# A change to a kernel

A Trainium2 kernel in Tile for eight cores. Each change is traced through the code before it is run; then its result is given, and at the end why.

## The inputs

From the reference program:

~~~python
D_MODEL = 1024
BATCH = 1
SEQ = 256
DEPTH = 2
GRID_W = 64
CTX_LEN = 256
MLA_HEADS = 8
MLA_NOPE = 64
MLA_ROPE = 32
MLA_V = 64
MLA_Q_LORA = 256
MLA_KV_LORA = 128
MLA_SCALE = (MLA_NOPE + MLA_ROPE) ** -0.5
NA_HEADS = 4
NA_HEAD_DIM = 64
NA_WIN_R = 8
NA_WIN_C = 16
NA_COL_BLOCK = 16
NA_KEY_COLS = 32
NA_SCALE = NA_HEAD_DIM ** -0.5
FT_GROUPS = 4
FT_GROUP_DIM = 64
N_EXPERTS = 16
N_GROUPS = 4
EXPERTS_PER_GROUP = N_EXPERTS // N_GROUPS
TOP_K = 2
EXPERT_FF = 256
ROPE_THETA = 10000.0
NORM_EPS = 1e-6
Q_BLOCK = 128
NEG_INF = -1e30
N_BRANCH = 3
MLA_WIDTH = MLA_HEADS * MLA_V
NA_WIDTH = NA_HEADS * NA_HEAD_DIM
FT_WIDTH = FT_GROUPS * FT_GROUP_DIM
IN_SPLITS = (MLA_Q_LORA, MLA_KV_LORA, MLA_ROPE, NA_WIDTH, NA_WIDTH, NA_WIDTH, FT_WIDTH)
IN_WIDTH = sum(IN_SPLITS)
kernel_name = 'hybrid_mla_natten_fnet_groupmoe_block'
_drawn_inputs = setup_float32
def setup_float32(seed: int = 0) -> dict:
    key = jax.random.key(0)
    ks = jax.random.split(key, 32)
    cnt = [0]
    def nrm(shape, scale):
        k = ks[cnt[0]]
        cnt[0] += 1
        return jax.random.normal(k, shape, jnp.float32) * scale
    D = D_MODEL
    L = DEPTH
    return {
        'x': nrm((BATCH, SEQ, D), 1.0),
        'c': nrm((BATCH, D), 1.0),
        'ctx': nrm((BATCH, CTX_LEN, D), 1.0),
        'c_ctx': nrm((D,), 1.0),
        'w_ada': nrm((L, D, 6 * D), 0.5 * D ** -0.5),
        'b_ada': nrm((L, 6 * D), 0.02),
        'norm1_g': 1.0 + nrm((L, D), 0.05),
        'norm2_g': 1.0 + nrm((L, D), 0.05),
        'w_in': nrm((L, D, IN_WIDTH), D ** -0.5),
        'q_norm_g': 1.0 + nrm((L, MLA_Q_LORA), 0.05),
        'w_q_up': nrm((L, MLA_Q_LORA, MLA_HEADS * (MLA_NOPE + MLA_ROPE)), MLA_Q_LORA ** -0.5),
        'kv_norm_g': 1.0 + nrm((L, MLA_KV_LORA), 0.05),
        'w_kv_up': nrm((L, MLA_KV_LORA, MLA_HEADS * (MLA_NOPE + MLA_V)), MLA_KV_LORA ** -0.5),
        'na_rpb': nrm((L, NA_HEADS, 2 * NA_WIN_R - 1, 2 * NA_WIN_C - 1), 0.1),
        'w_gate': nrm((L, D, N_BRANCH * D), D ** -0.5),
        'b_gate': nrm((L, N_BRANCH * D), 0.02),
        'w_br_mla': nrm((L, MLA_WIDTH, D), MLA_WIDTH ** -0.5),
        'w_br_na': nrm((L, NA_WIDTH, D), NA_WIDTH ** -0.5),
        'w_br_ft': nrm((L, FT_WIDTH, D), FT_WIDTH ** -0.5),
        'w_out': nrm((L, D, D), D ** -0.5),
        'router_w': nrm((D, N_EXPERTS), D ** -0.5),
        'router_bias': nrm((N_EXPERTS,), 0.01),
        'w_e_gate': nrm((L, N_EXPERTS, D, EXPERT_FF), D ** -0.5),
        'w_e_up': nrm((L, N_EXPERTS, D, EXPERT_FF), D ** -0.5),
        'w_e_down': nrm((L, N_EXPERTS, EXPERT_FF, D), EXPERT_FF ** -0.5),
        'final_norm_g': 1.0 + nrm((D,), 0.05),
    }
def setup_float32(seed=0):
    import zlib
    import numpy as np
    out = dict(_drawn_inputs(seed))
    spreads = {}
    factors = {'q_norm_g': 6.754, 'kv_norm_g': 8.0, 'na_rpb': 8.0, 'b_gate': 5.925}
    for name, (base, spread) in spreads.items():
        noise = np.random.default_rng([zlib.crc32(name.encode()), seed]).standard_normal(out[name].shape)
        drawn = base * np.exp(spread * noise) if base else spread * noise
        out[name] = jnp.asarray(drawn.astype(out[name].dtype))
    for name, factor in factors.items():
        out[name] = (out[name] * factor).astype(out[name].dtype)
    return out
def setup_inputs():
    return {k: jnp.asarray(v).astype(jnp.bfloat16) for k, v in setup_float32(0).items()}
~~~

## The kernel

This version passes the check below. Parts that the changes do not touch are left out, as marked.

~~~python
import math
import numpy as np
import ml_dtypes
import concourse.bass as bass
from concourse import mybir
BF = mybir.dt.bfloat16
F16 = mybir.dt.float16
F32 = mybir.dt.float32
ALU = mybir.AluOpType
ACT = mybir.ActivationFunctionType
AX = mybir.AxisListType
GROUPS = [list(range(8))]
# ... lines 13 to 19 stand in the diff
        "ctx": (None, ALL, None),
        "w_e_gate": (None, ALL, None, None),
        "w_e_up": (None, ALL, None, None),
        "w_e_down": (None, ALL, None, None),
    }
def _consts():
# ... lines 26 to 68 left out
        for e in range(2):
            sel[r, 2 * r + e, e, :] = 0.5
# ... lines 71 to 79 stand in the diff
    nc = tc.nc
# ... lines 81 to 86 stand in the diff
    pf = np.zeros((128, 400), np.float32)
    pf[:, 0:128] = C["ident"]
    pf[:, 128:256] = C["pair64"]
    pf[:, 256:384] = C["pair32"]
    pf[0:64, 384:400] = C["prio"]
    h["pf"] = nc.inline_tensor(pf, name="c_pf")
# ... lines 93 to 101 stand in the diff
            dbg(nc, name, ap)
    with (
        tc.sbuf_pool(name="cst", bufs=1) as cp,
# ... lines 105 to 111 left out
    ):
        def PS(name="mm"):
            return pb.tile([128, 512], F32, tag="mm", name=name)
        def PSS(name="sm"):
            return psm.tile([128, 512], F32, tag="sm", name=name)
# ... lines 117 to 119 left out
        gcnt = [0]
        def gate_on(ap2):
# ... lines 122 to 127 stand in the diff
        wada = {}
        def load_ada(l, part):
            if l not in wada:
                wada[l] = (wp.tile([128, 8, 768], BF, name=f"wada{l}", tag="we" if l else "wada"), wp.tile([1, 768], BF, name=f"bada{l}", tag="bada"))
            w, b = wada[l]
            wv = ins["w_ada"][l].rearrange("(k p) c -> p k c", p=128)
            if part == 0:
                for kk in range(0, 8, 4):
                    SP.dma_start(out=w[:, kk:kk + 4, 0:256], in_=wv[:, kk:kk + 4, bass.ds(pid * 256, 256)])
                SP.dma_start(out=b[:, 0:256], in_=ins["b_ada"][l:l + 1, bass.ds(pid * 256, 256)])
            else:
                SP.dma_start(out=w[:, :, 256:768], in_=wv[:, :, bass.ds(pid * 512 + 2048, 512)])
                SP.dma_start(out=b[:, 256:768], in_=ins["b_ada"][l:l + 1, bass.ds(pid * 512 + 2048, 512)])
# ... lines 141 to 144 left out
        load_ada(0, 0)
        bT = ap_.tile([128, 2], BF, name="badaT")
        S.dma_start(out=bT[:], in_=ins["b_ada"][0, bass.ds(pid * 256, 256)].rearrange("(k p) -> p k", p=128))
# ... lines 148 to 154 stand in the diff
        ident, prio = kpf[:, 0:128], kpf[0:64, 384:400]
        pair = {64: kpf[:, 128:256], 32: kpf[:, 256:384]}
        half_t = cp.tile([128, 2], F32, name="nhalf")
# ... lines 158 to 166 left out
        S.activation(out=th[:], in_=cc_[:], func=ACT.Tanh, scale=0.5)
        sc2 = ap_.tile([128, 8, 2], F32, name="sc_2")
        V.scalar_tensor_tensor(out=sc2[:], in0=th[:], scalar=1.0, in1=cc_[:], op0=ALU.add, op1=ALU.mult)
        V.tensor_scalar(out=sc2[:], in0=sc2[:], scalar1=0.5, scalar2=None, op0=ALU.mult)
        V.tensor_copy(scs[:, :, 0:2], sc2[:])
        V.tensor_tensor(out=scs[:, :, 32:34], in0=sc2[:], in1=scs[:, :, 0:2], op=ALU.subtract)
        sc4 = ap_.tile([128, 8, 4], BF, name="sc4")
        V.tensor_copy(sc4[:, :, 0:2], sc2[:])
        V.tensor_tensor(out=sc4[:, :, 2:4], in0=sc2[:], in1=sc4[:, :, 0:2], op=ALU.subtract)
# ... lines 176 to 178 left out
        def mod_part(l, c0, n, dst):
            w, b = wada[l]
            ps = PS("modps")
            for k in range(8):
                T.matmul(ps[0:64, :n], scs[:, k, :], w[:, k, c0:c0 + n], start=(k == 0), stop=False)
            T.matmul(ps[0:64, :n], onesb[:], b[:, c0:c0 + n], start=False, stop=True)
# ... lines 185 to 216 stand in the diff
            for q in range(4):
# ... lines 218 to 232 stand in the diff
        def gvec(ap1d, C_, NT, nm):
            W = 1024 // C_
            t = ap_.tile([128, W], BF, name=nm, tag=nm)
            src = bass.AP(ap1d.tensor, ap1d.offset, [[W, C_], [0, NT], [1, W]])
# ... lines 237 to 248 stand in the diff
            SP.dma_start(out=qg[:, 2:3], in_=ins["kv_norm_g"][l, :].rearrange("(t p) -> p t", p=128))
            if mid is not None:
                mid()
            qu = wp.tile([128, 2, 8, 128], BF, name=f"qu{l}", tag="qu")
            for t_ in range(2):
                SP.dma_start(out=qu[:, t_, :, 0:96], in_=ins["w_q_up"][l, t_ * 128:t_ * 128 + 128, :].rearrange("p (h e) -> p h e", h=8))
            W["qu"] = qu
            ku = wp.tile([128, 8, 2, 64], BF, name=f"ku{l}", tag="ku")
# ... lines 257 to 277 stand in the diff
                gv = ins["w_gate"][l].rearrange("(k p) c -> p k c", p=128)
                for b in range(3):
                    SP.dma_start(out=wg[:, :, b, :], in_=gv[:, :, bass.ds(pid * 128 + b * 1024, 128)])
                W["wg"] = wg
                bg = wp.tile([128, 3], BF, name=f"bg{l}", tag="bg")
                SP.dma_start(out=bg[:], in_=ins["b_gate"][l].rearrange("(b x) -> x b", b=3)[bass.ds(pid * 128, 128), :])
                W["bg0"] = bg
                return
            wb = wp.tile([128, 8, 128], BF, name=f"wb{l}", tag="wb")
            SP.dma_start(out=wb[0:64, :, :], in_=ins["w_br_mla"][l, :, bass.ds(pid * 128, 128)].rearrange("(h p) c -> p h c", p=64))
            SP.dma_start(out=wb[64:128, 0:4, :], in_=ins["w_br_na"][l, :, bass.ds(pid * 128, 128)].rearrange("(h p) c -> p h c", p=64))
            SP.dma_start(out=wb[64:128, 4:8, :], in_=ins["w_br_ft"][l, :, bass.ds(pid * 128, 128)].rearrange("(h p) c -> p h c", p=64))
            W["wb"] = wb
        def prep_b(l, W, pin):
# ... lines 292 to 312 stand in the diff
        mrT = ap_.tile([128, 8, 2, 2], F32, name="mrT")
        mpA0 = ap_.tile([128, 2, 2], F32, name="mpT")
        mps = PSS("mpsT")
# ... lines 316 to 320 left out
        V.tensor_tensor(out=mpA0[:], in0=mpv[:, :, 0], in1=bT[:].unsqueeze(2).to_broadcast([128, 2, 2]), op=ALU.add)
        V.tensor_tensor(out=mpA0[:], in0=mpv[:, :, 1], in1=mpA0[:], op=ALU.add)
        with tc.collective(replica_groups=GROUPS, shared_outs=[mrT[:]], sems=1) as cc:
            inc = cc.remote_dma_broadcast_einops(mrT[:], mpA0[:], remote_sem=cc.sems[0], repeat="R p h f -> S p R h f")
            cc.wait_inc(cc.sems[0], inc, acquire=[mrT[:]])
# ... lines 326 to 329 left out
        for l in range(2):
            SP.dma_start(out=zt[l * 15:(l + 1) * 15, 64:95], in_=rpf[l, bass.ds(pid // 2, 1)].rearrange("o d c -> (o d) c"))
        def hold0():
            gate_on(mpA0[0:1, 1, 0:2])
# ... lines 334 to 340 stand in the diff
        for l in range(2):
            t = cp.tile([48, 7, 64], BF, name=f"nab{l}")
            src = bass.AP(rpad[:].tensor, rpad[:].offset + l * 1920 + 4 * 128 + 16, [[1, 48], [128, 7], [1, 64]])
            SP.dma_start(out=t[:], in_=src)
            nabm.append(t)
# ... lines 346 to 354 stand in the diff
        SP.dma_start(out=sel[:], in_=h["sel"][bass.ds(pid, 1)].rearrange("o p e c -> (o p) e c"))
        rw = cp.tile([128, 8, 16], BF, name="k_rw")
# ... lines 357 to 367 stand in the diff
            S.activation(out=sq[:, :width], in_=src_ap, func=ACT.Square, accum_out=ss[:])
            ps = PSS("rs")
            T.matmul(ps[:, 0:1], pair[NT], ss[:], start=True, stop=True)
            ms = rp.tile([128, 1], F32, name="ms")
# ... lines 372 to 380 left out
        def transpose_dk(src, NT, width):
            ps = PS("tp")
# ... lines 383 to 393 left out
        def bcast(shape, dt, src, pattern, nm, alltoall=False):
            dst = ap_.tile(shape, dt, name=nm, tag={"r3": "r16", "ro": "r16"}.get(nm.split("_")[0], nm.split("_")[0]))
            with tc.collective(replica_groups=GROUPS, shared_outs=[dst[:]], sems=1) as cc:
                kw = {"rearrange" if alltoall else "repeat": pattern}
                inc = cc.remote_dma_broadcast_einops(dst[:], src, remote_sem=cc.sems[0], **kw)
                cc.wait_inc(cc.sems[0], inc, acquire=[dst[:]])
            return dst
        Xcur = xb
        for l in range(2):
            full = l == 0
            W = Ws[l]
            TT = 512 if full else 256
            r = rstd_of(Xcur[:], 64, 512, f"a{l}")
            nlc = 2 if full else 1
            if l == 0:
                hh = ap_.tile([128, 512], F32, name="hh")
                V.tensor_scalar(out=hh[:], in0=xb[:], scalar1=r[:], scalar2=None, op0=ALU.mult)
                ps = transpose_dk(hh, 64, 512)
# ... lines 412 to 424 left out
            if dbg is not None:
                hdb = ap_.tile([128, 512], F32, name="hdb", tag="r2")
                S.copy(hdb[:], hTf)
# ... lines 428 to 443 stand in the diff
                for dk in range(8):
                    for src in ((hiv, lov) if use_lo else (h16,)):
                        last = dk == 7 and (src is lov or not use_lo)
                        T.matmul(ps_ap, wcols(dk), src[:, dk, :], start=first, stop=last)
                        first = False
# ... lines 449 to 456 left out
            V.tensor_tensor(out=lg_[:], in0=lv, in1=W["qg"][:].unsqueeze(2).to_broadcast([128, 3, 64]), op=ALU.mult)
            sq = ap_.tile([128, 192], F32, name="lsq")
            S.activation(out=sq[:], in_=lat[:, 0:192], func=ACT.Square)
            lhi = rp.tile([128, 192], BF, name="lhi")
            llo = rp.tile([128, 192], BF, name="llo")
            lgf = lg_[:].rearrange("p a t -> p (a t)")
            S.copy(lhi[:], lgf)
# ... lines 464 to 473 stand in the diff
                T.matmul(po[:, 0:1], sq[:, 0:64], inv_n[:, 0:1], start=True, stop=False)
                T.matmul(po[:, 0:1], sq[:, 64:128], inv_n[:, 0:1], start=False, stop=True)
                T.matmul(po[:, 1:2], sq[:, 128:192], inv_n[:, 1:2], start=True, stop=True)
            ms = rp.tile([128, 2], F32, name="lms")
            V.tensor_scalar(out=ms[:], in0=rps[:, 0:2], scalar1=EPS, scalar2=None, op0=ALU.add)
            rt = rp.tile([128, 2], F32, name="lrt")
            G.tensor_tensor(out=rt[:], in0=ms[:], in1=half_t[:], op=ALU.pow)
# ... lines 481 to 486 stand in the diff
            qps = PS("qps")
            for hd in range(8):
                for t_ in range(2):
# ... lines 490 to 510 left out
            G.tensor_tensor(out=kt[64:128, 0, :], in0=kt[64:128, 0, :], in1=kt[64:128, 1, :], op=ALU.add)
            ktb = rp.tile([128, 2, 64], BF, name="ktb")
            G.tensor_copy(ktb[64:128, 0, :], kt[64:128, 0, :])
# ... lines 514 to 539 stand in the diff
            if not full:
# ... lines 541 to 568 stand in the diff
            if not full:
                G.memset(o1[0:64, 256:384], 0.0)
            def keys(prange, c0, lcs):
                a = r1v[prange, c0 // 32:c0 // 32 + 2]
                return a if lcs == 2 else a[:, 1]
            pcnt = [0]
            def softmax(sp, n):
                nm_ = rp.tile([128, 1], F32, name="nmax")
                V.tensor_reduce(out=nm_[:], in_=sp[:, :n], op=ALU.max, axis=AX.X, negate=True)
                P = rp.tile([128, 512], F16, name="P")
                sm = rp.tile([128, 1], F32, name="psum_")
# ... lines 580 to 586 stand in the diff
            def mla_scores(side, qi):
                ncols = 512 if side == 0 else 256
                sp = PS("sps")
                qs = lambda c0: r1v[:, c0 // 32 + side, 4 * qi:4 * qi + 4, :].rearrange("p r t -> p (r t)")
                kk = lambda c0: keys(slice(0, 128), c0, 2 if side == 0 else 1)
# ... lines 592 to 595 left out
            def na_scores(side):
                ncols = 512 if side == 0 else 256
                sp = PS("sps")
                qn = naq[:, side].rearrange("p r j -> p (r j)")
                if side == 0:
# ... lines 601 to 608 stand in the diff
                tpv = tp[:, 0:256].bitcast(F16)
                for k in range(n // 128):
                    T.transpose(tpv[:, k * 128:k * 128 + 128], Pn[:, k * 128:k * 128 + 128], ident16)
                V.tensor_copy(dst, tpv[:, :n].rearrange("p (k q) -> p k q", q=128))
            def pv(PT, side, p0, nq, ocol):
                op_ = PS("ops")
                nk = 4 if side == 0 else 2
                for k in range(nk):
                    lc, rh = (k // 2, k % 2) if side == 0 else (1, k)
                    T.matmul(op_[p0:p0 + 64, 0:nq], vt[:, lc, rh, p0:p0 + 64], PT[:, k, :], start=(k == 0), stop=(k == nk - 1))
                S.copy(o1[p0:p0 + 64, ocol:ocol + nq], op_[p0:p0 + 64, 0:nq])
            def mla_out(side, Pns):
                ncols = 512 if side == 0 else 256
                PT = ap_.tile([128, 4, 256], F16, name="PT")
                for qi in range(2):
                    p_T(Pns[qi], ncols, PT[:, 0:ncols // 128, qi * 128:qi * 128 + 128])
                pv(PT, side, 0, 256, side * 256)
            def na_out(side, Pn):
                ncols = 512 if side == 0 else 256
                PT = ap_.tile([128, 4, 128], F16, name="PTn")
                p_T(Pn, ncols, PT[:, 0:ncols // 128, :])
                pv(PT, side, 64, 128, side * 128)
# ... lines 631 to 637 stand in the diff
            def ft_b(uc):
                fo = PS("fo")
                i_ = 0
                for t_ in range(2):
                    for cs in range(2):
# ... lines 643 to 676 stand in the diff
                for hd in range(4):
                    T.matmul(mbv[:, half], W["wb"][64:128, hd, :], r2[64:128, 2 * hd + half, 0:nlc * 128], start=(hd == 0), stop=(hd == 3))
# ... lines 679 to 689 left out
            NT = 64 if full else 32
            mdt = BF if full else F16
            ms_ = ap_.tile([128, 8, nhl, NT], mdt, name=f"ms_{l}", tag="ms")
            uv = u[:, 0, :TT].rearrange("p (l r j) -> p r l j", l=nlc, r=8)
            msv = ms_[:].rearrange("p r h (l j) -> p r h l j", l=nlc)
            if full:
# ... lines 696 to 698 left out
                for lc in range(2):
                    V.tensor_tensor(out=msv[:, :, 1, lc], in0=uv[:, :, lc], in1=msv[:, :, 0, lc], op=ALU.subtract)
            else:
# ... lines 702 to 713 stand in the diff
            for k in range(8):
                for hl in range(nhl):
# ... lines 716 to 718 left out
            if full:
                Xp = xb[:]
# ... lines 721 to 727 stand in the diff
            hh2 = normmod(X1[:], modB[l][:, 1, :], modB[l][:, 2, :], NT, WD, r)
            h2hi, h2lo = hilo(transpose_dk(hh2, NT, WD), NT)
            r3 = bcast([128, 8, 8, NT], BF, h2hi, "R p k f -> S p R k f", f"r3_{l}")
            lg = PSS("lg")
            for dk in range(8):
                T.matmul(lg[0:NT, 0:16], h2hi[:, dk, :], rw[:, dk, :], start=(dk == 0), stop=False)
                T.matmul(lg[0:NT, 0:16], h2lo[:, dk, :], rw[:, dk, :], start=False, stop=(dk == 7))
# ... lines 735 to 742 stand in the diff
                for w_, pp in ((0, p1), (1, p2)):
# ... lines 744 to 754 stand in the diff
            S.activation(out=th_, in_=lg[0:NT, 0:16], func=ACT.Tanh, scale=0.5)
# ... lines 756 to 777 left out
            msel = sm_t(16, "msel")
# ... lines 779 to 798 left out
            g16 = ap_.tile([16, NT], F16, name=f"g16_{l}", tag="g16")
# ... lines 800 to 805 stand in the diff
                T.matmul(gp[:, :TT], sel[:, e, :], rg[:].rearrange("p r t -> p (r t)"), start=True, stop=True)
                S.copy(gb[:, e, :], gp[:, :TT])
# ... lines 808 to 820 left out
            nt = TT // 128
            mo = ap_.tile([128, CH, nt, WD], BF, name=f"mo_{l}", tag="r2")
            hv = hid[:].rearrange("p k (t x) -> p k t x", x=128)
# ... lines 824 to 833 stand in the diff
                moh = mo[:, n2 * cpw:n2 * cpw + cpw]
                with tc.collective(replica_groups=GROUPS, shared_outs=[rsh], shared_ins=[moh], sems=1) as cc:
# ... lines 836 to 841 stand in the diff
            D(f"X2_{l}", X2[:])
# ... lines 843 to 846 left out
        V.scalar_tensor_tensor(out=ot[:], in0=Xcur[:], scalar=r[:], in1=fg[:], op0=ALU.mult, op1=ALU.mult)
        ro = bcast([128, 8, 256], BF, ot[:], "R p f -> S p R f", "ro")
        ov = out[0].rearrange("(r j) (c n) -> c j r n", r=8, c=4)
        for cq in range(4):
            SP.dma_start(out=ov[cq], in_=ro[cq * 32:cq * 32 + 32])
~~~

## The check

Each version is built for the chip and then run in the instruction-level simulator with its race detector on. The run must end, and the outputs must be finite and agree with the reference within bounds. A version can fail by a data race, a semaphore race, a deadlock, NaN or inf, wrong values, a read of memory that it has not written, or a refusal by the build. The simulator fills memory that was never written with NaN and refuses most reads of bytes that still belong to an earlier tile. Tile gives a tile its slot at its first write; tiles of one tag take their slots in the order in which the code first writes them, while other ready work may be reordered; a deadlock over slots is found when the kernel is built. The race detector takes semaphore waits and drains, with what follows from them, as order. Queue order serves between TensorE's matmuls and transposes, except in the row-tile case below; on another engine it does not order a compute instruction's write after an earlier compute instruction's read, whatever the distance. It also counts as data races, when nothing orders them, two engines on one PSUM bank and 32-partition quadrant, reads included; two matmuls from different row tiles of one tiling mode into one bank and quadrant; and two Pool instructions in which different Q7 cores both read or both write the same 16 partitions, the cores being counted from each operand's start partition. A wait on an engine's compute instruction covers its earlier compute instructions. Most reads of SBUF or PSUM bytes last written under another tensor's name are refused, padding included.

## Change 1, to the kernel above

~~~diff
--- before.py
+++ after.py
@@ -13,7 +13,7 @@
 ALL = ("core_a", "core_b", "hbm")
 EPS = 1e-6
 MLA_SCALE = 96 ** -0.5
-F = 384
+F = 320
 def input_shard_spec():
     return {
         "x": (None, ALL, None),
@@ -71,9 +71,9 @@
     c["sel"] = sel
     prio = np.tile(np.arange(16, 0, -1, dtype=np.float32)[None], (64, 1))
     c["prio"] = prio
-    ms = np.zeros((2, 64), np.float32)
-    ms[0, 0:32] = 1
-    ms[1, 32:64] = 1
+    ms = np.zeros((34, 64), np.float32)
+    ms[[0, 32], 0:32] = 1
+    ms[[1, 33], 32:64] = 1
     c["msel"] = ms
     return c
 def kernel(tc, ins, outs, dbg=None):
@@ -81,6 +81,8 @@
     out = outs[0]
     V, S, G, T, SP = nc.vector, nc.scalar, nc.gpsimd, nc.tensor, nc.sync
     pid = nc.partition_id()
+    hid_ = pid // 2
+    odd = pid % 2
     C = _consts()
     h = {k: nc.inline_tensor(C[k], name="c_" + k) for k in ("rope", "sel")}
     h["maskb"] = nc.inline_tensor(C["mask"].astype(ml_dtypes.bfloat16), name="c_maskb")
@@ -93,9 +95,9 @@
     ph = np.zeros((128, 1376), np.uint16)
     ph[:, 0:128] = C["ident"].astype(np.float16).view(np.uint16)
     ph[:, 128:1152] = C["dft_n"].reshape(128, 1024).view(np.uint16)
-    ph[0:64, 1152:1280] = C["dft_d"].view(np.uint16)
+    ph[64:128, 1152:1280] = C["dft_d"].view(np.uint16)
     ph[0:48, 1280:1312] = C["skew"].astype(ml_dtypes.bfloat16).view(np.uint16)
-    ph[0:2, 1312:1376] = C["msel"].astype(ml_dtypes.bfloat16).view(np.uint16)
+    ph[0:34, 1312:1376] = C["msel"].astype(ml_dtypes.bfloat16).view(np.uint16)
     h["ph"] = nc.inline_tensor(ph.view(np.float16), name="c_ph")
     def D(name, ap):
         if dbg is not None:
@@ -122,6 +124,9 @@
             n = gcnt[0]
             gcnt[0] += 1
             SP.dma_start(out=gscr[:].bitcast(ap2.dtype)[n:n + 1, 0:2], in_=ap2)
+        warm = cp.tile([1, 2], F32, name="warm")
+        V.memset(warm[:], 0.0)
+        S.activation(out=warm[:], in_=warm[:], func=ACT.Tanh)
         cc_ = ap_.tile([128, 8, 2], BF, name="cvec")
         SP.dma_start(out=cc_[:, :, 0], in_=ins["c"][0, :].rearrange("(k p) -> p k", p=128))
         SP.dma_start(out=cc_[:, :, 1], in_=ins["c_ctx"][:].rearrange("(k p) -> p k", p=128))
@@ -148,7 +153,7 @@
         xb = ap_.tile([128, 512], BF, name="xb")
         for ch in range(2):
             for lc, nm in enumerate(("x", "ctx")):
-                S.dma_start(out=xb[ch * 64 + lc * 32: ch * 64 + lc * 32 + 32, :], in_=ins[nm][0, :, ch * 512: ch * 512 + 512])
+                G.dma_start(out=xb[ch * 64 + lc * 32: ch * 64 + lc * 32 + 32, :], in_=ins[nm][0, :, ch * 512: ch * 512 + 512])
         g1T = ap_.tile([128, 8], BF, name="g1T")
         S.dma_start(out=g1T[:], in_=ins["norm1_g"][0, :].rearrange("(k p) -> p k", p=128))
         kpf = cload("pf", [128, 400], F32, S)
@@ -185,32 +190,27 @@
             tmp = ap_.tile([2, 512], F32, name="modtmp")
             S.copy(tmp[:, :n], ps[32:34, :n])
             V.tensor_tensor(out=tmp[:, :n], in0=ps[0:2, :n], in1=tmp[:, :n], op=ALU.add)
-            S.copy(dst[:, 0, :], tmp[:, :n])
-            V.tensor_tensor(out=dst[:, 1, :], in0=tmp[:, :n], in1=dst[:, 0, :], op=ALU.subtract)
-        def mod_send(l, parts, m=None):
-            if m is None:
-                m = ap_.tile([2, 2, 768], BF, name=f"modp{l}", tag="modp")
+            S.copy(dst[0:2], tmp[:, :n])
+            V.tensor_tensor(out=dst[32:34], in0=tmp[:, :n], in1=dst[0:2], op=ALU.subtract)
+        def mod_send(l, parts):
+            n = sum(512 if p_ else 256 for p_ in parts)
+            m = ap_.tile([34, n], BF, name=f"modp{l}")
+            G.memset(m[:], 0.0)
+            o_ = 0
             for p_ in parts:
-                o_ = 256 if p_ else 0
                 w_ = 512 if p_ else 256
-                mod_part(l, o_, w_, m[:, :, o_:o_ + w_])
+                mod_part(l, 256 if p_ else 0, w_, m[:, o_:o_ + w_])
+                o_ += w_
             return m
-        def mod_share(m, dst):
-            with tc.collective(replica_groups=GROUPS, shared_outs=[dst[:]], sems=1) as cc:
-                inc = cc.remote_dma_broadcast_einops(dst[:], m, remote_sem=cc.sems[0], repeat="R p h f -> S p R h f")
-                cc.wait_inc(cc.sems[0], inc, acquire=[dst[:]])
         def mod_bcast_a(d, i_, gv, outt):
             ps = PS("mba")
             for ch in range(2):
                 r0 = 4 * i_ + 2 * ch
-                for hl in range(2):
-                    T.matmul(ps[ch * 64:ch * 64 + 64, :], msl[:], d[:, r0:r0 + 2, hl, :], start=(hl == 0), stop=(hl == 1))
-            if outt is not None:
-                if i_ == 0:
-                    S.copy(outt, ps[:])
-                else:
-                    V.scalar_tensor_tensor(out=outt, in0=ps[:], scalar=1.0, in1=gv, op0=ALU.add, op1=ALU.mult)
-            return ps
+                T.matmul(ps[ch * 64:ch * 64 + 64, :], msl[:], d[:, r0:r0 + 2, :], start=True, stop=True)
+            if i_ == 0:
+                S.copy(outt, ps[:])
+            else:
+                V.scalar_tensor_tensor(out=outt, in0=ps[:], scalar=1.0, in1=gv, op0=ALU.add, op1=ALU.mult)
         def mod_load_b(l, d, g2v):
             n = 512 if l == 0 else 256
             m = ap_.tile([128, 4, n], F32, name=f"modb{l}")
@@ -218,15 +218,15 @@
                 ps = PS("mbb")
                 if l == 0:
                     for ch in range(2):
-                        for hl in range(2):
-                            T.matmul(ps[ch * 64:ch * 64 + 64, :], msl[:], d[:, 2 * q + ch, hl, :], start=(hl == 0), stop=(hl == 1))
+                        T.matmul(ps[ch * 64:ch * 64 + 64, :], msl[:], d[:, 2 * q + ch, :], start=True, stop=True)
                 else:
                     for cq in range(4):
-                        for hl in range(2):
-                            T.matmul(ps[cq * 32:cq * 32 + 32, 0:256], msl[:, 0:32], d[:, 2 * q + cq // 2, hl, (cq % 2) * 256:(cq % 2) * 256 + 256],
-                                     start=(hl == 0), stop=(hl == 1), tile_position=(0, cq * 32))
+                        T.matmul(ps[cq * 32:cq * 32 + 32, 0:256], msl[:, 0:32], d[:, 2 * q + cq // 2, (cq % 2) * 256:(cq % 2) * 256 + 256],
+                                 start=True, stop=True, tile_position=(0, cq * 32))
                 if q == 2:
                     V.scalar_tensor_tensor(out=m[:, q, :], in0=ps[:, :n], scalar=1.0, in1=g2v, op0=ALU.add, op1=ALU.mult)
+                elif q == 0:
+                    S.activation(out=m[:, q, :], in_=ps[:, :n], func=ACT.Copy, scale=0.5)
                 else:
                     S.copy(m[:, q, :], ps[:, :n])
             return m
@@ -237,12 +237,12 @@
             SP.dma_start(out=t[:], in_=src)
             return t
         def load_a(l, W, hold=None, mid=None):
-            w = wp.tile([128, 8, 1440], BF, name=f"win{l}", tag="win")
+            w = wp.tile([128, 8, 416], BF, name=f"win{l}", tag="win")
             wv = ins["w_in"][l].rearrange("(k p) c -> p k c", p=128)
-            for kk in range(0, 8, 2):
-                if kk == 4 and hold is not None:
-                    hold()
-                SP.dma_start(out=w[:, kk:kk + 2, :], in_=wv[:, kk:kk + 2, :])
+            for kk in range(0, 8, 4):
+                SP.dma_start(out=w[:, kk:kk + 4, :], in_=wv[:, kk:kk + 4, 0:416])
+            if hold is not None:
+                hold()
             W["in"] = w
             qg = wp.tile([128, 3], BF, name=f"qg{l}", tag="qg")
             SP.dma_start(out=qg[:, 0:2], in_=ins["q_norm_g"][l, :].rearrange("(t p) -> p t", p=128))
@@ -257,21 +257,29 @@
             SP.dma_start(out=ku[:].rearrange("p h i e -> p (h i e)"), in_=ins["w_kv_up"][l])
             W["ku"] = ku
             W["qg0"] = qg
+        def load_na(l, W):
+            w = wp.tile([128, 8, 4, 64], BF, name=f"wna{l}", tag="wna")
+            wv = ins["w_in"][l].rearrange("(k p) c -> p k c", p=128)
+            for i_, c0 in enumerate((672, 928, 416, 1184)):
+                SP.dma_start(out=w[:, :, i_, :], in_=wv[:, :, bass.ds(hid_ * 64 + c0, 64)])
+            W["na"] = w
         def prep_a(l, W, pin):
             w, qu, qg = W["in"], W["qu"], W["qg0"]
             kr = wp.tile([128, 8, 128], BF, name=f"kr{l}", tag="kr")
             krd = kr[:].rearrange("p k (a d e) -> p k a d e", a=2, d=2)
             for d_ in range(2):
-                pin(G.tensor_copy(krd[:, :, 0, d_, :], w[:, :, 384:416]))
-                pin(G.tensor_copy(krd[:, :, 1, d_, 0:16], w[:, :, 400:416]))
-                pin(G.tensor_copy(krd[:, :, 1, d_, 16:32], w[:, :, 384:400]))
+                pin(V.tensor_copy(krd[:, :, 0, d_, :], w[:, :, 384:416]))
+                pin(V.tensor_copy(krd[:, :, 1, d_, 0:16], w[:, :, 400:416]))
+                pin(V.tensor_copy(krd[:, :, 1, d_, 16:32], w[:, :, 384:400]))
             W["kr"] = kr
             qgf = wp.tile([128, 3], F32, name=f"qgf{l}", tag="qgf")
-            pin(G.tensor_scalar(out=qgf[:, 0:2], in0=qg[:, 0:2], scalar1=MLA_SCALE, scalar2=None, op0=ALU.mult))
-            pin(G.tensor_copy(qgf[:, 2:3], qg[:, 2:3]))
+            pin(V.tensor_scalar(out=qgf[:, 0:2], in0=qg[:, 0:2], scalar1=MLA_SCALE, scalar2=None, op0=ALU.mult))
+            pin(V.tensor_copy(qgf[:, 2:3], qg[:, 2:3]))
             W["qg"] = qgf
-            pin(G.tensor_copy(qu[:, :, :, 96:112], qu[:, :, :, 80:96]))
-            pin(G.tensor_copy(qu[:, :, :, 112:128], qu[:, :, :, 64:80]))
+        def prep_q(W, pin):
+            qu = W["qu"]
+            pin(V.tensor_copy(qu[:, :, :, 96:112], qu[:, :, :, 80:96]))
+            pin(V.tensor_copy(qu[:, :, :, 112:128], qu[:, :, :, 64:80]))
         def load_b(l, W, part):
             if part == 0:
                 wg = wp.tile([128, 8, 3, 128], BF, name=f"wg{l}", tag="wg")
@@ -292,21 +300,24 @@
             bgf = wp.tile([128, 3], F32, name=f"bgf{l}", tag="bgf")
             pin(G.tensor_scalar(out=bgf[:], in0=W["bg0"][:], scalar1=0.5, scalar2=None, op0=ALU.mult))
             W["bg"] = bgf
-        def load_c(l, W):
-            wo = wp.tile([128, 8, 1024], BF, name=f"wo{l}", tag="wo")
+        def load_c(l, W, part):
             ov = ins["w_out"][l].rearrange("(k p) c -> p k c", p=128)
+            if part != 1:
+                W["wo"] = wp.tile([128, 8, 1024], BF, name=f"wo{l}", tag="wo")
             for kk in range(0, 8, 4):
-                SP.dma_start(out=wo[:, kk:kk + 4, :], in_=ov[:, kk:kk + 4, :])
-            W["wo"] = wo
-        def load_d(l, W):
-            we = wp.tile([128, 2, 2, 8, 256], BF, name=f"we{l}", tag="we")
-            wd = wp.tile([128, 2, 2, 1024], BF, name=f"wd{l}", tag="wd")
-            for e in range(2):
-                SP.dma_start(out=we[:, e, 0], in_=ins["w_e_gate"][l, e].rearrange("(k p) f -> p k f", p=128))
-                SP.dma_start(out=we[:, e, 1], in_=ins["w_e_up"][l, e].rearrange("(k p) f -> p k f", p=128))
-            for e in range(2):
-                SP.dma_start(out=wd[:, e], in_=ins["w_e_down"][l, e].rearrange("(k p) f -> p k f", p=128))
-            W["we"], W["wd"] = we, wd
+                if part in (kk // 4, 2):
+                    SP.dma_start(out=W["wo"][:, kk:kk + 4, :], in_=ov[:, kk:kk + 4, :])
+        def load_d(l, W, part):
+            if part == 2:
+                W["wd"] = wp.tile([128, 2, 2, 1024], BF, name=f"wd{l}", tag="wd")
+                for e in range(2):
+                    SP.dma_start(out=W["wd"][:, e], in_=ins["w_e_down"][l, e].rearrange("(k p) f -> p k f", p=128))
+                return
+            if part == 0:
+                W["we"] = wp.tile([128, 2, 2, 8, 256], BF, name=f"we{l}", tag="we")
+            e = part
+            SP.dma_start(out=W["we"][:, e, 0], in_=ins["w_e_gate"][l, e].rearrange("(k p) f -> p k f", p=128))
+            SP.dma_start(out=W["we"][:, e, 1], in_=ins["w_e_up"][l, e].rearrange("(k p) f -> p k f", p=128))
         Ws = [{}, {}]
         modA = [None, None]
         modB = [None, None]
@@ -334,7 +345,7 @@
             SP.dma_start(out=rpad[:].rearrange("l d c -> (l d) c"), in_=zt[:, bass.ds(16 - (pid % 2) * 16, 128)])
         load_a(0, Ws[0], hold=hold0)
         ident_pin = lambda i_: i_
-        prep_a(0, Ws[0], ident_pin)
+        load_na(0, Ws[0])
         maskb = cp.tile([48, 64], BF, name="k_mask")
         SP.dma_start(out=maskb[:], in_=h["maskb"][bass.ds(pid % 2, 1)].rearrange("o p c -> (o p) c"))
         nabm = []
@@ -346,9 +357,8 @@
         rope = cp.tile([128, 3, 64], F32, name="k_rope")
         SP.dma_start(out=rope[:], in_=h["rope"][bass.ds(pid, 1)].rearrange("o p a t -> (o p) a t"))
         load_b(0, Ws[0], 0)
-        prep_b(0, Ws[0], ident_pin)
         kph = cload("ph", [128, 1376], F16)
-        ident16, dftd = kph[:, 0:128], kph[0:64, 1152:1280]
+        ident16, dftd = kph[:, 0:128], kph[64:128, 1152:1280]
         dftn = kph[:, 128:1152].rearrange("p (a b c) -> p a b c", a=2, b=2)
         skew = kph[0:48, 1280:1312].bitcast(BF)
         sel = cp.tile([16, 2, 128], F16, name="k_sel")
@@ -357,11 +367,13 @@
         SP.dma_start(out=rw[:], in_=ins["router_w"][:, :].rearrange("(k p) e -> p k e", p=128))
         rbias = cp.tile([64, 16], BF, name="k_rb")
         SP.dma_start(out=rbias[:], in_=bass.AP(ins["router_bias"][:].tensor, 0, [[0, 64], [1, 16]]))
-        msl_t = cp.tile([2, 64], BF, name="k_msl")
-        SP.dma_start(out=msl_t[:].bitcast(F16), in_=h["ph"][0:2, 1312:1376])
+        msl_t = cp.tile([34, 64], BF, name="k_msl")
+        SP.dma_start(out=msl_t[:].bitcast(F16), in_=h["ph"][0:34, 1312:1376])
         msl = msl_t
         g1v1 = gvec(ins["norm1_g"][1, :], 2, 64, "n1g1")
         g2vs = [gvec(ins["norm2_g"][l, :], 2 if l == 0 else 4, 64 if l == 0 else 32, f"n2g{l}") for l in range(2)]
+        load_ada(0, 1)
+        load_b(0, Ws[0], 1)
         def rstd_of(src_ap, NT, width, nm):
             sq = ap_.tile([128, 512], BF, name="sqj")
             ss = rp.tile([128, 1], F32, name="ss")
@@ -428,16 +440,14 @@
                 D(f"h1_{l}", hdb[:])
             h16 = ap_.tile([128, 8, 64], F16, name=f"h16_{l}", tag="h16")
             S.copy(h16[:], hTf.rearrange("p (k t) -> p k t", k=8))
-            r16 = ap_.tile([128, 8, 8, nlc * 32], F16, name=f"r16_{l}", tag="r16")
-            r1 = ap_.tile([128, 12, 8, 32], BF, name=f"r1_{l}", tag="r1")
+            r16 = ap_.tile([128, 8, 8, 64], F16, name=f"r16_{l}", tag="r16")
+            r1 = ap_.tile([128, F // 32, 8, 32], BF, name=f"r1_{l}", tag="r1")
             nsend = 2
             cst_ = tc.collective(replica_groups=GROUPS, shared_outs=[r16[:], r1[:]], sems=2)
             cc = cst_.__enter__()
-            inc = cc.remote_dma_broadcast_einops(r16[:], h16[:, :, 0:nlc * 32], remote_sem=cc.sems[0], repeat="R p k t -> S p R k t")
+            inc = cc.remote_dma_broadcast_einops(r16[:], h16[:], remote_sem=cc.sems[0], repeat="R p k t -> S p R k t")
             cc.wait_inc(cc.sems[0], inc, acquire=[r16[:]])
-            if l == 1:
-                prep_a(1, W, tc.keep_in_program_order)
-                prep_b(1, W, tc.keep_in_program_order)
+            prep_a(l, W, tc.keep_in_program_order)
             win = W["in"]
             def proj_T(ps_ap, wcols, use_lo):
                 first = True
@@ -464,10 +474,6 @@
             V.tensor_tensor(out=llo[:], in0=lgf, in1=lhi[:], op=ALU.subtract)
             src1 = ap_.tile([128, 8, F], BF, name=f"src1_{l}", tag="src1")
             src16 = src1[:].bitcast(F16)
-            kps = PS("kps")
-            for hd in range(8):
-                T.matmul(kps[0:64, hd * 64:hd * 64 + 64], W["ku"][:, hd, 0, :], lhi[:, 128:192], start=True, stop=False)
-                T.matmul(kps[0:64, hd * 64:hd * 64 + 64], W["ku"][:, hd, 0, :], llo[:, 128:192], start=False, stop=True)
             rps = PSS("rps")
             for hf in range(2):
                 po = rps[hf * 64:hf * 64 + 64, :]
@@ -481,6 +487,11 @@
             dg = rp.tile([64, 2, 64], F32, name="ldg")
             V.tensor_tensor(out=dg[:], in0=ident[0:64, 0:64].unsqueeze(1).to_broadcast([64, 2, 64]),
                             in1=rt[0:64, :].unsqueeze(2).to_broadcast([64, 2, 64]), op=ALU.mult)
+            prep_q(W, tc.keep_in_program_order)
+            kps = PS("kps")
+            for hd in range(8):
+                T.matmul(kps[0:64, hd * 64:hd * 64 + 64], W["ku"][:, hd, 0, :], lhi[:, 128:192], start=True, stop=False)
+                T.matmul(kps[0:64, hd * 64:hd * 64 + 64], W["ku"][:, hd, 0, :], llo[:, 128:192], start=False, stop=True)
             vps = PS("vps")
             T.matmul(vps[64:128, :], lhi[:, 128:192], W["ku"][:, :, 1, :], start=True, stop=False)
             T.matmul(vps[64:128, :], llo[:, 128:192], W["ku"][:, :, 1, :], start=False, stop=True)
@@ -514,26 +525,10 @@
             G.tensor_tensor(out=ktb[64:128, 1, :], in0=kt[64:128, 0, :], in1=ktb[64:128, 0, :], op=ALU.subtract)
             G.tensor_copy(src1[64:128, :, 128:256], ktb[64:128].rearrange("p a t -> p (a t)").unsqueeze(1).to_broadcast([64, 8, 128]))
             S.activation(out=src16[64:128, :, 256:320], in_=vps[64:128, :].rearrange("p (a t) -> p a t", a=8), func=ACT.Copy, scale=rt[64:128, 1:2])
-            nps, fps_ = PS("nps"), PS("ftp")
-            for hd in range(4):
-                proj_T(nps[0:64, hd * 64:hd * 64 + 64], lambda dk: win[:, dk, 416 + hd * 64:480 + hd * 64], False)
-                proj_T(nps[0:64, 256 + hd * 64:320 + hd * 64], lambda dk: win[:, dk, 672 + hd * 64:736 + hd * 64], False)
-                proj_T(fps_[0:64, hd * 64:hd * 64 + 64], lambda dk: win[:, dk, 1184 + hd * 64:1248 + hd * 64], False)
-            nvp = PSS("nvp")
-            for dk in range(8):
-                T.matmul(nvp[64:128, 0:256], h16[:, dk, :], win[:, dk, 928:1184], start=(dk == 0), stop=(dk == 7))
-            nq4 = nps[0:64, 0:256].rearrange("p (h l e j) -> p h l e j", h=4, l=2, e=2)
-            sq4 = src16[0:64, :, 320:352].rearrange("p (h e) (l j) -> p h e l j", h=4, l=2)
-            for lc in range(2):
-                S.activation(out=sq4[:, :, :, lc, :], in_=nq4[:, :, lc], func=ACT.Copy, scale=0.125)
-            V.tensor_copy(src16[0:64, :, 256:320].rearrange("p (h e) t -> p h e t", h=4),
-                          nps[0:64, 256:512].rearrange("p (h t) -> p h t", h=4).unsqueeze(2).to_broadcast([64, 4, 2, 64]))
-            S.copy(src16[0:64, :, 352:384], fps_[0:64, 0:256].rearrange("p (s j) -> p s j", s=8))
-            S.copy(src16[64:128, :, 320:384].rearrange("p (a e) f -> p a e f", e=2),
-                   nvp[64:128, 0:256].rearrange("p (a o f) -> p a o f", a=4, o=1).to_broadcast([64, 4, 2, 64]))
             inc = cc.remote_dma_broadcast_einops(r1[:], src1[:].rearrange("p s (x t) -> p s x t", t=32), remote_sem=cc.sems[1], rearrange="R p S x t -> S p x R t")
             cc.wait_inc(cc.sems[1], inc, acquire=[r1[:]])
             cst_.__exit__(None, None, None)
+            prep_b(l, W, tc.keep_in_program_order)
             if l == 0:
                 for t in nabm:
                     tc.keep_in_program_order(V.tensor_tensor(out=t[:], in0=t[:], in1=maskb[:].unsqueeze(1).to_broadcast([48, 7, 64]), op=ALU.add))
@@ -541,28 +536,40 @@
                 xq = ap_.tile([128, 256], F32, name="xq")
                 for cq in range(4):
                     tc.keep_in_program_order(G.tensor_copy(xq[cq * 32:cq * 32 + 32, :], Xcur[(cq // 2) * 64:(cq // 2) * 64 + 32, (cq % 2) * 256:(cq % 2) * 256 + 256]))
+            gate_on(r1[0:1, 0, 0, 0:2])
+            if l == 0:
+                load_ada(1, 0)
+                load_ada(1, 1)
+                load_c(0, W, 0)
+            else:
+                load_d(1, W, 1)
             gt = ap_.tile([128, 3, TT], F32, name=f"gt_{l}", tag="gt")
-            for b3 in range(3):
+            def gates(b3):
                 gps = PS("gps")
                 for dk in range(8):
-                    T.matmul(gps[:, :TT], W["wg"][:, dk, b3, :], r16[:, :, dk, :].rearrange("p r (l j) -> p l r j", l=nlc), start=(dk == 0), stop=(dk == 7))
+                    T.matmul(gps[:, :TT], W["wg"][:, dk, b3, :], r16[:, :, dk, 0:nlc * 32].rearrange("p r (l j) -> p l r j", l=nlc), start=(dk == 0), stop=(dk == 7))
                 S.activation(out=gt[:, b3, :], in_=gps[:, :TT], func=ACT.Tanh, scale=0.5, bias=W["bg"][:, b3:b3 + 1])
-            gate_on(r1[0:1, 0, 0, 0:2])
-            if l == 0:
-                load_ada(0, 1)
-                load_b(0, W, 1)
-                load_ada(1, 0)
-                load_ada(1, 1)
+            r16m = lambda dk: r16[:, :, dk, :].rearrange("p r (l j) -> p l r j", l=2)
+            kvp, qup = PS("kvp"), PS("qup")
+            for i_, pp in ((0, kvp), (2, qup)):
+                for dk in range(8):
+                    T.matmul(pp[:], W["na"][:, dk, i_:i_ + 2, :].rearrange("p a c -> p (a c)"), r16m(dk), start=(dk == 0), stop=(dk == 7))
+            kv16 = ap_.tile([128, 512], F16, name="kv16")
+            S.copy(kv16[:], kvp[:])
+            naq = ap_.tile([64, 2, 8, 16], F16, name="naq")
+            S.activation(out=naq[:].rearrange("p l r j -> p (l r) j"), in_=qup[0:64, :].rearrange("p (x j) -> p x j", j=32)[:, :, bass.ds(odd * 16, 16)], func=ACT.Copy, scale=0.125)
+            u16 = ap_.tile([128, 256], F16, name="u16")
+            if full:
+                V.tensor_copy(u16[64:128, :], qup[64:128, bass.ds(odd * 256, 256)])
             else:
-                load_c(1, W)
+                V.tensor_copy(u16[64:128, :], qup[64:128, 0:256])
             vt = ap_.tile([128, 2, 2, 128], F16, name=f"vt_{l}", tag="vt")
+            vtp = PSS("vtp")
+            vtv = vtp[:, 0:128].bitcast(F16)
+            for k in range(4):
+                T.transpose(vtv[:, k * 64:k * 64 + 64], kv16[64:128, k * 128:k * 128 + 128], kph[64:128, 64:128])
+            V.tensor_copy(vt[:].rearrange("p a b c -> p (a b) c")[:, :, 64:128], vtv[:, 0:256].rearrange("p (a c) -> p a c", a=4))
             r1f = r1[:].bitcast(F16)
-            naq = rp.tile([64, 2, 8, 16], F16, name="naq")
-            G.tensor_copy(naq[:], r1f[0:64, 10].rearrange("p r (l j) -> p l r j", l=2))
-            for rr in range(4):
-                for lc in range(2):
-                    G.tensor_copy(vt[32 * rr:32 * rr + 32, lc].rearrange("p h (x f) -> p h x f", x=4),
-                                  r1f[64 + 32 * lc:96 + 32 * lc, 8:12].rearrange("p x (h r) f -> p r h x f", r=4)[:, rr])
             r1v = r1[:]
             o1w = 512 if full else 384
             o1 = ap_.tile([128, o1w], F16, name=f"o1_{l}", tag="o1")
@@ -580,7 +587,7 @@
                 S.activation(out=P[:, :n], in_=sp[:, :n], func=ACT.Exp, bias=nm_[:], accum_out=sm[:])
                 ri = rp.tile([128, 1], F32, name="rinv")
                 V.reciprocal(out=ri[:], in_=sm[:])
-                Pn = ap_.tile([128, 512], F16, name="Pn%d" % (pcnt[0] % 3))
+                Pn = ap_.tile([128, 512], F16, name="Pn%d" % (pcnt[0] % 4))
                 pcnt[0] += 1
                 V.tensor_scalar(out=Pn[:, :n], in0=P[:, :n], scalar1=ri[:], scalar2=None, op0=ALU.mult)
                 return Pn
@@ -601,8 +608,8 @@
                     for r4 in range(4):
                         T.matmul(sp[32 * r4:32 * r4 + 32, 0:256], skew, nabm[l][:, 3 - r4:7 - r4, :].rearrange("p a b -> p (a b)"),
                                  start=True, stop=False, tile_position=(0, 32 * r4), skip_group_check=True)
-                    T.matmul(sp[:, 0:256], qn, r1f[0:64, 8], start=False, stop=True, skip_group_check=True)
-                T.matmul(sp[:, ncols - 256:ncols], qn, r1f[0:64, 9], start=True, stop=True)
+                    T.matmul(sp[:, 0:256], qn, kv16[0:64, 0:256], start=False, stop=True, skip_group_check=True)
+                T.matmul(sp[:, ncols - 256:ncols], qn, kv16[0:64, 256:512], start=True, stop=True)
                 return softmax(sp, ncols)
             def p_T(Pn, n, dst):
                 tp = PSS("ptp")
@@ -631,7 +638,7 @@
             def ft_a():
                 fps = PS("fps")
                 for t_ in range(2):
-                    T.matmul(fps[:, t_ * 128:t_ * 128 + 128], r1f[0:64, 11, 4 * t_:4 * t_ + 4, :].rearrange("p r t -> p (r t)"), dftd, start=True, stop=True)
+                    T.matmul(fps[:, t_ * 128:t_ * 128 + 128], u16[64:128, t_ * 128:t_ * 128 + 128], dftd, start=True, stop=True)
                 uc = ap_.tile([128, 256], F16, name="uc")
                 S.copy(uc[:], fps[:, 0:256])
                 return uc
@@ -643,34 +650,43 @@
                         T.matmul(fo[64:128, 0:256], uc[:, t_ * 128 + cs * 64:t_ * 128 + cs * 64 + 64], dftn[:, t_, cs, :], start=(i_ == 0), stop=(i_ == 3))
                         i_ += 1
                 S.copy(o1[64:128, nlc * 128:nlc * 128 + 256], fo[64:128, 0:256])
+            pn0 = na_scores(0)
+            if full:
+                pn1 = na_scores(1)
+            uc = ft_a()
+            gates(0)
+            gates(1)
+            na_out(0, pn0)
+            ft_b(uc)
+            if full:
+                na_out(1, pn1)
+            gates(2)
             p00 = mla_scores(0, 0)
             p01 = mla_scores(0, 1)
+            for rr in range(4):
+                for lc in range(2):
+                    G.tensor_copy(vt[32 * rr:32 * rr + 32, lc, :, 0:64].rearrange("p h (x f) -> p h x f", x=2),
+                                  r1f[64 + 32 * lc:96 + 32 * lc, 8:10].rearrange("p x (h r) f -> p r h x f", r=4)[:, rr])
             if full:
-                uc = ft_a()
                 p10 = mla_scores(1, 0)
                 p11 = mla_scores(1, 1)
-                mla_out(0, (p00, p01))
-                pn0 = na_scores(0)
-                ft_b(uc)
+                mpB0 = mod_send(0, [1])
+            mla_out(0, (p00, p01))
+            if full:
                 mla_out(1, (p10, p11))
-                pn1 = na_scores(1)
-                na_out(0, pn0)
-                na_out(1, pn1)
-            else:
-                pn0 = na_scores(0)
-                uc = ft_a()
-                mla_out(0, (p00, p01))
-                ft_b(uc)
-                na_out(0, pn0)
             D(f"o1_{l}", o1[:])
             r2 = bcast([128, 8, o1w], F16, o1[:], "R p f -> S p R f", f"r2_{l}")
-            gate_on(r2[0:1, 0, 0:2])
             if l == 0:
-                load_c(0, W)
-                mrB0 = wp.tile([2, 8, 2, 512], BF, name="mrB0", tag="win")
-                mod_share(mod_send(0, [1])[:, :, 256:768], mrB0)
-            else:
-                load_d(1, W)
+                mp1 = mod_send(1, [0, 1])
+                mrB0 = wp.tile([34, 8, 512], BF, name="mrB0", tag="win")
+                mr1 = wp.tile([34, 8, 768], BF, name="mr1", tag="mr1")
+                with tc.collective(replica_groups=GROUPS, shared_outs=[mrB0[:], mr1[:]], sems=2) as cc:
+                    for i_, (d_, m_) in enumerate(((mrB0, mpB0), (mr1, mp1))):
+                        inc = cc.remote_dma_broadcast_einops(d_[:], m_[:], remote_sem=cc.sems[i_], repeat="R p f -> S p R f")
+                        cc.wait_inc(cc.sems[i_], inc, acquire=[d_[:]])
+                gate_on(mr1[0:1, 0, 0:2])
+                load_c(0, W, 1)
+                load_d(0, W, 2)
             ma, mb, mc = PS("ma"), PS("mb"), PS("mc")
             mbv = mb[:, :TT].rearrange("p (l r e j) -> p e l r j", l=nlc, r=8, e=2)
             for half in range(2):
@@ -702,12 +718,10 @@
                 V.tensor_tensor(out=msv[:, :, 0, 0], in0=uv[:, :, 0], in1=u[:, 1, :TT].rearrange("p (r j) -> p r j", r=8), op=ALU.add)
             rm = bcast([128, 8, nhl * NT], mdt, ms_[:].rearrange("p r h t -> p r (h t)"), "R p S f -> S p R f", f"rm_{l}", alltoall=True)
             if l == 0:
+                modB[0] = mod_load_b(0, mrB0, g2vs[0][:])
                 gate_on(rm[0:1, 0, 0:2])
-                mp1 = mod_send(1, [0, 1])
-                load_d(0, W)
-                modB[0] = mod_load_b(0, mrB0, g2vs[0][:])
-                mr1 = wp.tile([2, 8, 2, 768], BF, name="mr1", tag="win")
-                mod_share(mp1[:], mr1)
+                load_d(0, W, 0)
+                load_d(0, W, 1)
             CH = 2 if full else 4
             WD = 1024 // CH
             yp = PS("yp")
@@ -721,7 +735,7 @@
             else:
                 Xp = xq[:]
             X1 = ap_.tile([128, WD], F32, name=f"X1_{l}", tag="X1")
-            V.scalar_tensor_tensor(out=X1[:], in0=yp[:, :WD], scalar=0.5, in1=modB[l][:, 0, :], op0=ALU.mult, op1=ALU.mult)
+            V.tensor_tensor(out=X1[:], in0=yp[:, :WD], in1=modB[l][:, 0, :], op=ALU.mult)
             V.tensor_tensor(out=X1[:], in0=X1[:], in1=Xp, op=ALU.add)
             D(f"X1_{l}", X1[:])
             r = rstd_of(X1[:], NT, WD, f"b{l}")
@@ -735,8 +749,8 @@
             if l == 0:
                 modA[1] = ap_.tile([128, 2, 512], F32, name="modA1")
                 for i_ in range(2):
-                    mod_bcast_a(mr1[:, :, :, 0:256], i_, g1v1[:], modA[1][:, i_, :])
-                modB[1] = mod_load_b(1, mr1[:, :, :, 256:768], g2vs[1][:])
+                    mod_bcast_a(mr1[:, :, 0:256], i_, g1v1[:], modA[1][:, i_, :])
+                modB[1] = mod_load_b(1, mr1[:, :, 256:768], g2vs[1][:])
             hg_ps = {}
             def gate_up(e, f):
                 p1, p2 = PS("hg"), PS("hu")
@@ -744,11 +758,6 @@
                     for dk in range(8):
                         T.matmul(pp[:, :TT], W["we"][:, e, w_, dk, f * 128:f * 128 + 128], r3[:, :, dk, :], start=(dk == 0), stop=(dk == 7))
                 hg_ps[e, f] = p1, p2
-            if l == 0:
-                gate_on(r3[0:1, 0, 0, 0:2])
-                load_a(1, Ws[1])
-                load_b(1, Ws[1], 0)
-                load_b(1, Ws[1], 1)
             def sm_t(w_, nm):
                 return ap_.tile([64, w_], F32, name="g_" + nm)[0:NT]
             th_ = sm_t(16, "th")
@@ -800,6 +809,13 @@
             S.copy(g16[:], gtp[0:16, 0:NT])
             rg = bcast([16, 8, NT], F16, g16[:], "R p f -> S p R f", f"rg_{l}")
             gate_up(0, 1)
+            if l == 0:
+                gate_on(rg[0:1, 0, 0:2])
+                load_a(1, Ws[1])
+                load_na(1, Ws[1])
+                load_b(1, Ws[1], 0)
+                load_b(1, Ws[1], 1)
+                load_c(1, Ws[1], 2)
             gb = ap_.tile([128, 2, TT], F32, name=f"gb_{l}", tag="gt")
             for e in range(2):
                 gp = PS("gp")
@@ -824,10 +840,13 @@
             rs = ap_.tile([128, WD], BF, name=f"rs_{l}", tag="rs")
             cpw = CH // 2
             for n2 in range(2):
+                dpl = [PS("dps") for t_ in range(nt)]
+                for ks in ((0, 1, 2), (3,)):
+                    for t_ in range(nt):
+                        for k in ks:
+                            T.matmul(dpl[t_][:], hv[:, k, t_], W["wd"][:, k // 2, k % 2, n2 * 512:n2 * 512 + 512], start=(k == 0), stop=(k == 3))
                 for t_ in range(nt):
-                    dps = PS("dps")
-                    for k in range(4):
-                        T.matmul(dps[:], hv[:, k, t_], W["wd"][:, k // 2, k % 2, n2 * 512:n2 * 512 + 512], start=(k == 0), stop=(k == 3))
+                    dps = dpl[t_]
                     eng = S.copy if t_ % 2 else V.tensor_copy
                     eng(mo[:, n2 * cpw:n2 * cpw + cpw, t_, :], dps[:].rearrange("p (c n) -> p c n", c=cpw))
                 rsh = rs[n2 * 64:n2 * 64 + 64]
@@ -836,6 +855,10 @@
                     inc = cc.remote_dma_broadcast_einops(rsh, moh.rearrange("p c t n -> p (c t) n"), remote_sem=cc.sems[0],
                                                          reduce="R (S j) a n -> S (a j) n", op=ALU.add)
                     cc.wait_inc(cc.sems[0], inc, acquire=[rsh], acquire_for_writing=[moh])
+            if l == 0:
+                gate_on(rs[64:65, 0:2])
+                load_d(1, Ws[1], 2)
+                load_d(1, Ws[1], 0)
             X2 = ap_.tile([128, WD], F32, name=f"X2_{l}", tag="X2")
             V.tensor_tensor(out=X2[:], in0=rs[:], in1=modB[l][:, 3, :], op=ALU.mult)
             V.tensor_tensor(out=X2[:], in0=X2[:], in1=X1[:], op=ALU.add)
~~~

### Trace

1. Diff, in order.
   - F 384→320. msel gets 34 rows, hi and lo parts at rows 0:2 and 32:34. `hid_` and `odd` are added. dft_d moves to rows 64:128 of ph.
   - A `warm` tile is added; the xb loads move to the Pool queue.
   - mod_part, mod_send, mod_bcast_a and mod_load_b use [34, n] tiles and one K=34 matmul. The factor 0.5 moves into modB q=0.
   - win shrinks to 416 columns; load_na adds tag "wna". prep_a goes to Vector and prep_q is split off. load_c and load_d get parts.
   - Loads move earlier or later on SP. r16 is 64 wide in both layers; r1 and src1 follow F.
   - The NA and FT projections leave src1 and are recomputed from r16 (kvp, qup, kv16, naq, u16, vtp).
   - Pn rotates over 4. The attention stages are reordered. One collective carries mrB0 and mr1.
   - The down projection holds `dpl` PSUM tiles.

2. msel and the mod tiles. `G.memset(m[:], 0.0)` covers all 34 rows; `S.copy(dst[0:2], ...)` and Vector into `dst[32:34]` then fill four of them. Rows 2..31 are zeros in both m and msl, so K=34 gives hi + lo. Vector's two inputs, tmp and dst[0:2], both start at partition 0. Widths: part [1] gives n=512; [0, 1] gives 768, with slices 0:256 and 256:768. The readers use `mr1[:, :, 0:256]` and `256:768`, which agrees. For the column tiles, K=34 at `tile_position=(0, cq * 32)` needs a row tile of 64 by columns of 32, a legal 32-aligned position.

3. Does the 0.5 survive? q==0 is written with scale=0.5, and X1 becomes a plain product of yp and modB[:, 0]. The product is unchanged. yp in PSUM is the only PSUM input.

4. Weight columns. The splits are 256, 128, 32, so NA q starts at 416, k at 672, v at 928 and FT at 1184. load_na takes (672, 928, 416, 1184) + 64*(pid//2): slots 0 and 1 are k and v, slots 2 and 3 are q and u. The matmul over `i_:i_ + 2` puts k in rows 0:64 of kvp and v in rows 64:128; q and u lie likewise in qup. All 256 columns of the slot are loaded before use.

5. Token order. r16m gives columns (l, r, j), l=2, r=8, j=32. The old q packing sent half e of the 32 tokens to core 2h+e; `bass.ds(odd * 16, 16)` picks the same half. Old FT sent lc 0 to even cores and lc 1 to odd ones; `odd * 256` picks the same. In layer 1 both cores take 0:256; the reader of odd cores' FT rows is not printed. kv16[0:64, 0:256] is lc 0 and 256:512 is lc 1, as r1f blocks 8 and 9 were. Register offsets stand on the free dimension of PSUM reads, element-aligned.

6. V transposes. For k=0..3, kv16[64:128, k*128:+128] goes to vtv[:, k*64:+64], with identity kph[64:128, 64:128]. Input, identity and output are all fp16; each run is 64 elements, or 128 bytes, so every pair is an aligned word, which the Trainium skill's PSUM page asks of 2-byte transposes. k = 2*lc + rh matches `(a b)` of vt. The MLA half comes from r1f rows 64:128, blocks 8:10, f = 2*32 = 64. Both halves of vt are written before their pv reads.

7. ft_a: u16[64:128] against dftd at 64:128, both starting at partition 64. Both matmuls of one bank use the same row tile.

8. Slots. win goes win0, mrB0, win1: win0's last readers are the latent projections, and mrB0 is read by mod_load_b(0) before win1 is loaded behind rg. "we" goes wada1, we0, we1; mod_send(1) precedes we0, and we0's gate_up precedes we1. bada1 may wait for mod_send(0, [1]); that needs only weights already issued on SP (`load_ada(0, 1)` is early) and PE work not fed by the stalled DMAs. No cycle appears. Pn: pn0=Pn0, pn1=Pn1, p00=Pn2, p01=Pn3, p10=Pn0, p11=Pn1, and both na_out calls come before p10. dpl holds four mm tiles in layer 0; gate_up(0,0) and (0,1) may hold as many. The pool's bufs are left out.

9. src1 needs its bytes listed, since F shrank and writers were removed while the send still takes `src1[:]`, all 128 partitions by 8 by 320.
   - Columns 0:256 carry q and k, hi and lo, 64 tokens each. Printed: `src1[64:128, :, 128:256]`; the rest stands partly in unprinted lines.
   - Rows 64:128, columns 256:320: `S.activation(out=src16[64:128, :, 256:320], ...)` writes MLA v.
   - Rows 0:64, columns 256:320: the old writer was `V.tensor_copy(src16[0:64, :, 256:320]...`, the NA keys. It is among the removed lines.

   Does a new line replace it? The added text holds memsets of `warm` and `m` only; o1's memset is old and covers another tile. No added line names src1 or src16. Unprinted lines 490 to 510 are unchanged; in the old kernel a write to that block there would have been redundant with the NA key copy, so nothing printed suggests one.

10. Following it: `src1[:].rearrange("p s (x t) -> p s x t", t=32)` with x=10 includes x=8 and 9 on partitions 0:64. For each of 8 destinations that is 64 rows by 64 elements by 2 bytes, 8 KiB. In layer 0 this is the first src1 tile, so the DMA reads bytes that no instruction wrote, NaN-filled. Is it harmless because nobody reads the result? The consumers of r1 are blocks 0 to 7 for scores, r1f[64:96+...] blocks 8:10 for vt, and r1[0:1, 0, 0, 0:2] for the gate; none touches rows 0:64 of blocks 8 and 9. So outputs would stay finite, but the send itself is a read of unwritten memory, which the check refuses. The kernel pads the comparable hole in o1 with `G.memset(o1[0:64, 256:384], 0.0)` before its own broadcast; no such line guards src1.

11. The remaining places. gate_on calls number seven before (hold0, r1 twice, r2 twice, rm, r3) and seven after (hold0, r1 twice, mr1, rm, rg, rs), so gscr's rows suffice. `load_d(1, W, 1)` finds W["we"] made by part 0 at the end of layer 0. The gates slice r16 `0:nlc * 32`, so the wider layer-1 tile keeps its meaning. prep_q writes columns 96:128 of qu before qps reads them.

12. Weighing: layout, slots, PSUM operands and order close on printed lines. The one open fault is the unwritten block of src1, sent in layer 0 on every schedule and every core. The forecast is a read of never-written memory at that send; the nearest alternative is the same bytes reported as NaN on the way, and a pass remains only if an unprinted line fills the block.

Verdict before the run: it reads memory that it has not written, or goes out of bounds (chance of passing: 17 in 100).

### Result

The version read memory that it had not written, or went out of bounds.

~~~text
concourse.bass_interp.WorkerFailure: Worker process crashed during simulation: 1 (exit code 1), 2 (exit code 1), 3 (exit code 1), 4 (exit code 1), 5 (exit code 1), 6 (exit code 1), 7 (exit code 1), 8 (exit code 1)
Worker 1 raised RuntimeError: Attempt to read data for sbuf tensor src1_0_386 (id: 63) accessed memory that's partially uninitialized
(The other workers' errors are in this exception's `raised`, and on stderr.)
~~~

## Trying a fix

Steps 9 and 10 found it. Every worker refuses `src1_0_386`, layer 0's src1: the send takes all 128 partitions by 8 by 320, while `src1[0:64, :, 256:320]` lost its NA-key writer. A repair can define that block in each layer before the send; the other printed sends are fully written.

~~~diff
--- before.py
+++ after.py
@@ -475,4 +475,5 @@
             src1 = ap_.tile([128, 8, F], BF, name=f"src1_{l}", tag="src1")
             src16 = src1[:].bitcast(F16)
+            G.memset(src1[0:64, :, 256:320], 0.0)
             rps = PSS("rps")
             for hf in range(2):
~~~

The zeros define the 64 rows by 8 by 64 elements that the send lacked, in both layers, and no consumer reads them. The memset starts at partition 0 and stays off the rows 64:128 of `src1` that the printed Pool copies write; no space is added. The risk is a later fault that this crash hid: slots of the mm pool, space for the new tiles, or the recomputed NA and FT paths. Their printed lines agree, so a pass is likelier. Chance of passing: 72 in 100.

The patched version passed the check.

The run confirms that the block in `src1[0:64, :, 256:320]` was the only unwritten memory that the check met, and that no later fault was hidden; the patched version was not run on a chip. The patch cures the refused read and gives up only a small write on Pool in each layer. That no consumer reads the zeros leans on left-out lines; if none does, the patch changes no output and only meets the check's rule. The try was wrong to count the slots of the mm pool and the space for new tiles among the faults that the crash could hide: both are settled when the kernel is built, and change 1 had already reached the simulation.

## Why change 1 failed

The rule comes from the check: most reads of memory that the version has not written are refused, this send's among them, and it reads every byte of its source, whether or not a receiver uses it. Before the change the NA keys filled this block. That the refused read is this send is likely, since the message names the tensor and not the instruction.

On a chip the send would carry stale bytes. The printed reader of blocks 8 and 9 takes `r1f[64 + 32 * lc:96 + 32 * lc, 8:10]`, rows 64:128 alone, so likely only the checker objects.

The trace in hindsight. The forecast was right. Step 9 decided it by listing src1's writers by rows and columns, and step 10's sum of 8 KiB per destination holds.

Step 9's doubt about an unprinted writer is settled by the message and the patched version together: src1 was partly unwritten, and zeroing that block alone let the version pass. Step 10's claim that no consumer touches rows 0:64 of blocks 8 and 9 leans on left-out score lines. In step 11, seven gate_on calls before and after are right for the printed calls. Step 8 left the pools' bufs open; a deadlock over slots is found at the build, so the first run, which reached the simulation, already settled that none follows there.

To carry over. When a change removes writers of a packed send tile or narrows it, list for the whole range still sent which instruction writes each partition range and column range, including blocks that no receiver reads.
